# A change to a kernel

A Trainium2 kernel in Tile. Each change is traced through the code before it is run; then its result is given, and at the end why.

## The inputs

From the reference program:

~~~python
D_MODEL = 1024
BATCH = 1
SEQ = 256
DEPTH = 2
PLE_DIM = 256
Q_BLOCK = 128
RNN_WIDTH = 512
RNN_BLOCKS = 8
CONV_WIDTH = 4
LRU_C = 8.0
DSA_HEADS = 8
DSA_HEAD_DIM = 64
IDX_HEADS = 4
IDX_DIM = 64
DSA_TOPK_MAX = 256
MLA_HEADS = 16
MLA_Q_LORA = 512
MLA_KV_LORA = 256
MLA_NOPE = 64
MLA_ROPE = 32
MLA_V = 64
ROPE_BASE = 10000.0
D_FF = 4 * D_MODEL
DN_ALPHA = (2 * DEPTH) ** 0.25
DN_BETA = (8 * DEPTH) ** -0.25
LN_EPS = 1e-5
RMS_EPS = 1e-6
N_EVEN = (DEPTH + 1) // 2
N_ODD = DEPTH // 2
EVEN_SPLITS = (RNN_WIDTH, RNN_WIDTH, DSA_HEADS * DSA_HEAD_DIM, DSA_HEAD_DIM, DSA_HEAD_DIM,
               IDX_HEADS * IDX_DIM, IDX_DIM, IDX_HEADS)
EVEN_IN = sum(EVEN_SPLITS)
EVEN_MIX = RNN_WIDTH + DSA_HEADS * DSA_HEAD_DIM
MLA_DOWN = MLA_Q_LORA + MLA_KV_LORA + MLA_ROPE
MLA_MIX = MLA_HEADS * MLA_V
MIX_WIDTH = D_MODEL // 2
RET_HEAD_DIM = 128
RET_HEADS = MIX_WIDTH // RET_HEAD_DIM
RET_CHUNK = 128
RWKV_HEAD_DIM = 64
RWKV_HEADS = MIX_WIDTH // RWKV_HEAD_DIM
AAA_LORA = 64
def setup_inputs(seed=0):
    out = dict(first_inputs(seed))
    for name, value in second_inputs(seed + 1).items():
        if name != "x":
            out[name + "_2"] = value
    return out
def setup_inputs(seed=0):
    import zlib
    import numpy as np
    out = dict(_drawn_inputs(seed))
    spreads = {}
    factors = {'hy_conv_b': 5.038,
     'hy_ga_b': 8.0,
     'hy_gx_b': 8.0,
     'mla_q_norm': 8.0,
     'mla_kv_norm': 8.0,
     'norm1_g_2': 3.151,
     'norm2_g_2': 3.28,
     'final_norm_g_2': 8.563,
     'b_gate_2': 8.0,
     'ret_gn_g_2': 8.0,
     'rwkv_k_k_2': 32.28,
     'rwkv_k_a_2': 4.115,
     'rwkv_gn_g_2': 31.327,
     'b_router_group_2': 7.672,
     'b_router_expert_2': 14.646}
    for name, (base, spread) in spreads.items():
        noise = np.random.default_rng([zlib.crc32(name.encode()), seed]).standard_normal(out[name].shape)
        drawn = base * np.exp(spread * noise) if base else spread * noise
        out[name] = __import__('jax').numpy.asarray(drawn.astype(out[name].dtype))
    for name, factor in factors.items():
        out[name] = (out[name] * factor).astype(out[name].dtype)
    return out
~~~

## The kernel

This version passes the check below. Parts that the changes do not touch are left out, as marked.

~~~python
import math
from contextlib import ExitStack
import numpy as np
import concourse.bass as bass
import concourse.tile as tile
from concourse import mybir
FT = mybir.dt.float32
FR = mybir.dt.float32r
BF = mybir.dt.bfloat16
I32 = mybir.dt.int32
U32 = mybir.dt.uint32
AF = mybir.ActivationFunctionType
OP = mybir.AluOpType
AX = mybir.AxisListType
ENG = mybir.EngineType
PSUM = bass.MemoryType.PSUM
T = 256
D = 1024
L = 2
ALPHA = 4.0 ** 0.25
NEG = -1.0e30
VECS = [
    ("ln1_g", 16), ("ln1_b", 16), ("ln2_g", 16), ("ln2_b", 16),
    ("hy_conv_w", 16), ("hy_conv_b", 4), ("hy_ga_b", 4), ("hy_gx_b", 4), ("hy_lambda", 4),
    ("mla_q_norm", 4), ("mla_kv_norm", 2),
    ("c_2", 8), ("norm1_g_2", 16), ("norm2_g_2", 16), ("final_norm_g_2", 8),
    ("b_ada_2", 96), ("b_gate_2", 48), ("ret_gn_g_2", 8), ("rwkv_mu_2", 28),
    ("rwkv_w0_2", 8), ("rwkv_a0_2", 8), ("rwkv_k_k_2", 8), ("rwkv_k_a_2", 8),
    ("rwkv_r_k_2", 8), ("rwkv_gn_g_2", 8), ("conv_w_2", 24),
]
VOFF = {}
_o = 0
for _n, _k in VECS:
    VOFF[_n] = (_o, _k)
    _o += _k
NVEC = _o
CSIZE = [("ident", 128), ("cz", 128), ("freq", 1), ("bd1", 128), ("rst", 256),
         ("mga", 128), ("xm", 384), ("x0t", 64), ("i2", 64), ("tri", 128), ("io", 64)]
COFF = {}
_o = 0
for _n, _k in CSIZE:
    COFF[_n] = (_o, _k)
    _o += _k
NCON = _o
def constants():
    f = np.float32
    c = {n: np.zeros((128, k), f) for n, k in CSIZE}
    c["ident"][:] = np.eye(128)
    s = np.arange(128)
    c["cz"][:] = np.where(s[None, :] <= s[:, None], 0.0, NEG)
    t = np.arange(T)
    rel = (t[None, :] - s[:, None] - 128).astype(f)
    freq = f(10000.0) ** (-np.arange(0, 32, 2, dtype=f) / f(32))
    ang = t.astype(f)[None, :] * freq.astype(f)[:, None]
    i = s % 16
    rope = np.stack([np.cos(ang)[i], np.sin(ang)[i] * np.where((s % 32) < 16, -1.0, 1.0)[:, None]], axis=1)
    dec = np.zeros((128, 4, T), f)
    for h in range(4):
        lg = math.log1p(-2.0 ** (-5.0 - h))
        dist = t[None, :] - s[:, None]
        dec[:, h] = np.where(dist >= 0, np.exp(lg * np.maximum(dist, 0)), 0.0) * 128.0 ** -0.5
    c["freq"][:, 0] = (f(10000.0) ** (-np.arange(64, dtype=f) / f(64)))[s % 64]
    c["bd1"][:] = (s[:, None] // 64) == (s[None, :] // 64)
    c["rst"][:] = np.where(t % 64 == 0, 0.0, 1.0)[None, :]
    u = s % 64
    v = np.arange(64)
    c["mga"][:, :64] = u[:, None] < v[None, :]
    c["mga"][:, 64:] = u[:, None] <= v[None, :]
    for b in range(6):
        n = 2 ** b
        c["xm"][:, b * 64:(b + 1) * 64] = ((u[:, None] // (2 * n)) == (v[None, :] // (2 * n))) \
            & ((u[:, None] // n) % 2 == 1) & ((v[None, :] // n) % 2 == 0)
    c["x0t"][:] = ((v[None, :] // 2) == (u[:, None] // 2)) & (v[None, :] % 2 == 1) & (u[:, None] % 2 == 0)
    c["i2"][:] = u[:, None] == v[None, :]
    c["tri"][:] = s[:, None] < s[None, :]
    c["io"][:] = v[None, :]
    return {"con": np.concatenate([c[n] for n, _ in CSIZE], axis=1), "rope": rope.astype(f), "dec": dec, "rel": rel}
def tiled(w, kc):
    w = np.asarray(w)
    *lead, r, c = w.shape
    n = 1024 // kc
    w = np.concatenate([w, np.zeros((*lead, r, -c % (2 * n)), np.float32)], axis=-1)
    w = w.reshape(*lead, r // (kc * 128), kc, 128, -1, 2, n)
# ... lines 84 to 91 left out
def layout(a):
    g = {}
    g["vec"] = np.concatenate(
        [np.asarray(a[n]).reshape(-1, 128) for n, _ in VECS], axis=0).T
    g.update(constants())
# ... lines 97 to 114 left out
    order = [4 * (2 * (rc // 2) + o // 2) + 2 * (rc % 2) + o % 2 for rc in range(4) for o in range(4)]
    r = w[:, order, 64:].reshape(512, 2, 256)
    rot = np.concatenate([w[:, order, 80:], w[:, order, 64:80]], axis=2).reshape(512, 2, 256)
# ... lines 118 to 138 left out
    for n in ("w_exp_gate", "w_exp_up"):
        g[n] = rowwise(a[n + "_2"], 4, 512)[:, :, :, 0]
    g["w_exp_down"] = rowwise(a["w_exp_down_2"], 4, 512)[:, :, 0]
# ... lines 142 to 149 left out
class Prog:
    def __init__(self, ctx, tc, g, out):
        self.tc, self.nc, self.g, self.out = tc, tc.nc, g, out
        nc = self.nc
        self.down = self.ple = self.r = None
        self.sums = None
        self.fine = False
        self.cst = ctx.enter_context(tc.tile_pool(name="cst", bufs=1))
        self.wp = ctx.enter_context(tc.tile_pool(name="wp", bufs=7))
        self.ps = ctx.enter_context(tc.tile_pool(name="ps", bufs=8, space=PSUM))
        self.sm = ctx.enter_context(tc.tile_pool(name="sm", bufs=4))
# ... lines 161 to 164 left out
        w, w1 = (self.wp.tile([128, 2048], FT, name="w", tag="w") for _ in range(2))
# ... lines 166 to 173 left out
    def consts(self):
# ... lines 175 to 184 left out
        self.modc = self.cst.tile([128, L, 48], FT, name="modc")
# ... lines 186 to 196 left out
    def enter(self, phase):
# ... lines 198 to 201 left out
        if phase == "dense":
            self.ap = self.rp = self.pool("ap_dense")
            self.sp = self.pool("sp_dense", 3)
            self.slots = {"t4": 16, "t2": 10, "t1": 8}
        elif phase == "mix":
# ... lines 207 to 210 left out
            self.slots = {"t4": 7, "h4": 4, "r4": 9, "t2": 8, "t1": 6}
        else:
# ... lines 213 to 216 left out
            self.slots = {"t4": 4, "t2": 2, "t1": 4}
    def pool(self, name, bufs=1, right=False):
        p = self.tc.tile_pool(name=name, bufs=bufs, reuse_waits="tile", side="right" if right else "left")
        return (self.right if right else self.stack).enter_context(p)
    def open_ring(self):
# ... lines 222 to 225 left out
        self.turn = 0
# ... lines 227 to 237 left out
    def v(self, n, a, k=1):
        o, _ = VOFF[n]
# ... lines 240 to 242 left out
    def table(self, func, after=None):
        junk = self.sm.tile([128, 1], FT, name="junk", tag="junk", bufs=1)
        e = self.eps[1e-5]
        self.nc.scalar.activation(junk, e if after is None else after, func, bias=e, scale=0.0)
    def bank(self):
        return self.ps.tile([128, 512], FT, name="bank", tag="bank")
    def t4(self, name, dt=FT, tag="t4"):
        pool = self.rp if tag == "r4" else self.ap
        return pool.tile([128, 1024], dt, name=name, tag=tag, bufs=self.slots[tag])
    def t2(self, name, dt=FT):
        return self.rp.tile([128, 512 * 4 // mybir.dt.size(dt)], dt, name=name, tag="t2", bufs=self.slots["t2"])
    def t1(self, name, dt=FT):
        return self.ap.tile([128, 256 * 4 // mybir.dt.size(dt)], dt, name=name, tag="t1", bufs=self.slots["t1"])
    def q4(self, name, dt=FT, tag="t4"):
        return self.t4(name, dt, tag).rearrange("p (c t) -> p c t", c=4)
    def r4(self, name, dt=FT):
        return self.q4(name, dt, "r4")
    def act(self, name, n=8, dt=FT, tag="t4"):
# ... lines 261 to 268 left out
    def wsplit(self, src, kc, fresh=False, pool=False):
        nc = self.nc
        h = self.t4("fh", FR) if fresh else self.sp.tile([128, 1024], FR, name="wh", tag="wh")
        hv = h.rearrange("p (c n) -> p c n", c=kc)
        nc.scalar.activation(hv, src, AF.Copy)
        l = self.t4("fl", FR) if fresh else self.sp.tile([128, 1024], FR, name="wl", tag="wl")
        lv = l.rearrange("p (c n) -> p c n", c=kc)
        (nc.gpsimd if fresh or pool else nc.vector).tensor_tensor(lv, src, hv.bitcast(FT), op=OP.subtract)
# ... lines 277 to 279 left out
        self.nc.vector.tensor_tensor(l, src, h.bitcast(FT), op=OP.subtract)
# ... lines 281 to 287 left out
    def gemm(self, *a, **k):
        for _ in self.gemm_steps(*a, **k):
            pass
    def gemm_steps(self, ap, kc, c0, nblk, x, evac, fresh=False, pool=(), first=None):
        tb = 2048 // kc // 128
        xb = max(1, 1024 // kc // 128)
        for j in range(0, nblk, tb):
            nb = min(tb, nblk - j)
            v = first.pop(0) if first else self.wload(ap, kc, 0, c0 * kc // 2048 + j // tb, -(-nb // xb))
# ... lines 297 to 323 left out
    def weave(self, main, side, rate, endless=False):
        res, credit = [None, None], 0.0
        live = True
        while live:
            units = None
            try:
                units = next(main)
# ... lines 331 to 333 left out
            while side and (credit > 0 or not (live or endless)):
                try:
                    credit -= next(side)
# ... lines 337 to 339 left out
    def beside(self, main, side):
        res, need, live = [None, None], 0.0, [True, True]
        while live[0] or live[1]:
            if live[0] and (need <= 0 or not live[1]):
                try:
                    need += next(main)
# ... lines 346 to 349 left out
            elif live[1]:
                try:
                    n = next(side)
# ... lines 353 to 358 left out
    def partial(self, z, n, pre=None):
        nc = self.nc
        ps = self.bank()
# ... lines 362 to 367 left out
        s = self.t1("part")
        nc.vector.tensor_copy(s[:m], ps[:m, :T])
        return s[:m], m
    def rstd_tokens(self, sq, n, eps, fill=lambda n: None, units=0, out=None):
        s, m = self.partial(sq, n)
        fill(units)
        return self.rstd_end(s, m, n, eps, out)
    def rstd_sums(self, sums, n, eps, out=None):
        s = self.t1("part")
# ... lines 377 to 380 left out
        ps = self.bank()
# ... lines 382 to 392 left out
    def rstd(self, sq, n, eps, fill=lambda n: None, units=(0, 0)):
        r = self.by_token(self.rstd_tokens(sq, n, eps, fill, units[0]))
        fill(units[1])
        return r
    def rms(self):
        r, self.r = self.r, None
        if r is None:
            r = self.rstd_tokens(self.squares(self.x), 8, 1e-6)
        return r
    def squares(self, z, tag="t4"):
        o = Act([self.q4("sq", tag=tag) for _ in z.q])
        for a, b in zip(o.q, z.q):
            for h in (0, 2):
                self.nc.scalar.activation(a[:, h:h + 2], b[:, h:h + 2], AF.Square)
        return o
    def bc(self, r):
        return r[:, None, :].to_broadcast([128, 4, T])
    def layer_norm(self, z, gname, bname, i, y, h=None, l=None, fill=lambda n: None, n=(0, 0, 0, 0), pre=None, post=None):
        nc = self.nc
        with self.ordered():
# ... lines 413 to 417 left out
            sq = Act([self.q4("sq") for _ in z.q])
# ... lines 419 to 436 left out
            if h is None:
                self.r = self.rstd_tokens(sq, 8, 1e-6, lambda n: (self.ada_take(), fill(n)), n[4])
# ... lines 439 to 441 left out
    def start(self):
        nc = self.nc
        self.xh, self.xl = self.act("xh", 8, FR), self.act("xl", 8, FR)
# ... lines 445 to 450 left out
    def softmax_pair(self, lg, n, scale, hs=2):
# ... lines 452 to 455 left out
        p = (self.t1 if hs * n <= T else self.t2)("pr")[:, :hs * n].rearrange("p (h n) -> p h n", h=hs)
# ... lines 457 to 464 left out
    def pv_pair(self, p0, p1, v, outh, outl):
# ... lines 466 to 473 left out
        ta = self.t2("pta").rearrange("p (u t) -> p u t", u=2)
        nc.vector.tensor_copy(ta, a)
        tb = self.t1("ptb").rearrange("p (u t) -> p u t", u=2)
# ... lines 477 to 487 left out
    def hy_index(self, iq, ikv, vt, mask):
        nc = self.nc
        ps = self.bank()
# ... lines 491 to 496 left out
        for i in range(2):
            n = 128 * (i + 1)
            isc = self.t1("isc")
            ps = [self.bank().rearrange("p (u t) -> p u t", u=2) for _ in range(2)]
# ... lines 501 to 506 left out
            for u in range(2):
                r = self.t2("rl").rearrange("p (u t) -> p u t", u=2)
                nc.scalar.activation(r[:, :, :n], ps[u][:, :, :n], AF.Relu)
                rl.append(r)
# ... lines 511 to 518 left out
            c3 = self.t1("c3")[:, :128]
# ... lines 520 to 530 left out
            mb = self.t1("mb", BF)
            nc.vector.tensor_copy(mb[:, :n], isc[:, :n])
            mask.append(mb)
    def hy_recurrent(self, xr, gy, mh, ml):
# ... lines 535 to 543 left out
        for wn, bn in (("hy_ga_w", "hy_ga_b"), ("hy_gx_w", "hy_gx_b")):
            w = self.t2(wn).rearrange("p (c d) -> p c d", c=4)
# ... lines 546 to 553 left out
            sg.append(o)
# ... lines 555 to 586 left out
    def hy_attention(self, qq, kk, slp, rel, mask, vt, mh, ml):
        nc = self.nc
        def logits(hq):
            pr = {}
            for i in range(2):
                n = 128 * (i + 1)
                lg = [self.bank().rearrange("p (u t) -> p u t", u=2) for _ in range(2)]
# ... lines 594 to 622 left out
    def hybrid(self):
# ... lines 624 to 626 left out
        kk = self.t1("kk")
# ... lines 628 to 646 left out
        for _ in range(2):
            next(steps)
        self.consts()
        for _ in range(2):
            next(steps)
        vt = self.t1("vt")[:, :136].rearrange("p (i c) -> p i c", i=2)
# ... lines 653 to 655 left out
        rel = self.t1("rel", BF)[:, :T]
        relf = self.t1("relf")
        nc.scalar.dma_start(relf, g["rel"])
        nc.vector.tensor_copy(rel, relf)
        slp = self.t2("slp", BF).rearrange("p (h t) -> p h t", h=8)
        for h in range(8):
            nc.vector.tensor_scalar(slp[:, h], self.identb, 8.0 * 2.0 ** -(h + 1), None, op0=OP.mult)
        mh, ml = self.act("mh", 8, FR), self.act("ml", 8, FR)
# ... lines 664 to 669 left out
    def mla_start(self):
        dn = self.act("dn")
        self.down = dn, self.gemm_steps(self.g["mla_w_down"], 8, 0, 8, (self.xh, self.xl), self.to_act(dn), True)
        next(self.down[1])
    def mla(self):
        nc, g = self.nc, self.g
        rope = self.t2("rope").rearrange("p (c t) -> p c t", c=2)
        nc.scalar.dma_start(rope, g["rope"])
        cos, sin = rope[:, 0], rope[:, 1]
        if not self.down:
            self.mla_start()
            next(self.down[1])
        dn, down = self.down
        part = {}
        self.ada_end()
        for _ in range(3):
            next(down)
        self.weave(self.mla_norm(part, "mla_kv_norm", dn, 0, 2), down, 1.0)
        kr = self.t1("kr")
# ... lines 689 to 726 left out
        mh, ml = self.act("mh", 8, FR), self.act("ml", 8, FR)
        czb = self.t1("czb", BF)[:, :128]
        nc.vector.tensor_copy(czb, self.c("cz"))
        up = self.gemm_steps(g["mla_w_uq"], 4, 0, 16, part["mla_q_norm"], evac)
        for _ in range(8):
            next(up)
        def side():
            yield from up
            yield from self.ada_side()
        def logits(hq):
            pr = {}
            for i in range(2):
                n = 128 * (i + 1)
                qs = slice(i * 128, (i + 1) * 128)
                lg = [self.bank().rearrange("p (u t) -> p u t", u=2) for _ in range(2)]
# ... lines 742 to 761 left out
        def attention():
            last = None
            for hq in range(5):
                if hq == 2:
                    for _ in up:
# ... lines 767 to 780 left out
    def mla_norm(self, part, name, dn, c0, n):
# ... lines 782 to 788 left out
        h, l = self.q4("lh", FR), self.q4("ll", FR)
# ... lines 790 to 801 left out
    def mix_out(self, w, m):
        nc = self.nc
        def evac(j, n, ps):
            xs = self.x.two(j, n)
            nc.vector.scalar_tensor_tensor(xs, xs, ALPHA, ps[:, :n * T], op0=OP.mult, op1=OP.add)
        for k, _ in enumerate(self.gemm_steps(w, 8, 0, 8, m, evac)):
            if k == 1:
                self.ple_parts()
    def ple_load(self, i):
        pt = self.t2("pt").rearrange("p (c t) -> p c t", c=2)
        self.nc.scalar.dma_start(pt, self.g["pT"][i].rearrange("p (c t) -> p c t", c=2))
        self.ple = i, pt
    def ple_parts(self):
        i, pt = self.ple
        pth = self.t2("pth", FR).rearrange("p (c t) -> p c t", c=2)
        ptl = self.t2("ptl", FR).rearrange("p (c t) -> p c t", c=2)
# ... lines 818 to 820 left out
        for half in w:
            h, l = (self.t4("pw", FR).rearrange("p (c n) -> p c n", c=2) for _ in range(2))
            self.split(half, h, l)
            ws.append((h, l))
        self.ple = ws, (Act([pth]), Act([ptl]))
    def ple_units(self, sums):
        ws, x = self.ple
        self.ple = None
        for j in range(8):
            if j % 2 == 0:
                sums.append(self.bank())
            self.mm3(sums[-1][:, j % 2 * T:(j % 2 + 1) * T], *ws[j // 4], j % 4 * 128, *x, 2)
            yield
    def mlp(self, i):
        nc, g = self.nc, self.g
        h, hh, hl = self.act("h"), self.act("hh", 8, FR), self.act("hl", 8, FR)
# ... lines 837 to 841 left out
        def fill(n):
            for _ in range(n):
                next(units, None)
        def first(q):
            rh, rl = self.act("rh", 8, FR), self.act("rl", 8, FR)
            def evac(j, n, ps):
                r = self.t2("sg")
# ... lines 849 to 856 left out
        ahead = first(0)
        self.layer_norm(self.x, "ln1_g", "ln1_b", i, h, hh, hl, fill, (1, 5, 1, 1), lambda: next(ahead[2]))
        fill(8)
        e = self.act("e")
        for k, ps in enumerate(sums):
            nc.scalar.activation(e.two(2 * k), ps, AF.Copy)
        xs = self.x.two
        def evac_g(j, n, ps):
            s = self.t2("sg")
            nc.scalar.activation(s[:, :n * T], ps[:, :n * T], AF.Sigmoid)
            nc.vector.tensor_tensor(e.two(j, n), e.two(j, n), s[:, :n * T], op=OP.mult)
            nc.vector.scalar_tensor_tensor(xs(j, n), h.two(j, n), ALPHA, e.two(j, n), op0=OP.mult, op1=OP.add)
        acc = [self.bank() for _ in range(4)]
# ... lines 870 to 878 left out
        for q in range(4):
            rh, rl, steps = first(q) if q else ahead
            if done:
                for _ in range(2):
                    next(steps)
                second(*done)
            for _ in steps:
# ... lines 886 to 889 left out
        for j in range(4):
            nc.vector.tensor_tensor(xs(2 * j, 2), xs(2 * j, 2), acc[j], op=OP.add)
        if i == 0:
            self.xh, self.xl = self.act("xh", 8, FR), self.act("xl", 8, FR)
            self.layer_norm(self.x, "ln2_g", "ln2_b", i, self.x, self.xh, self.xl, self.ada_fill, (1, 5, 2, 3), self.mla_start,
                            lambda: next(self.down[1]))
# ... lines 896 to 909 left out
    def setup_second(self):
# ... lines 911 to 922 left out
        pi = self.t1("pi", I32)
        nc.sync.dma_start(pi, self.g["pos"].to_broadcast([128, T]))
        ang = self.t1("ang")
# ... lines 926 to 928 left out
        for j in (0, 1):
            k = self.t1("turns")
# ... lines 931 to 934 left out
            r = self.t1("angr")
# ... lines 936 to 962 left out
    def ada_fill(self, n):
        for _ in range(n):
            next(self.ada_gen, None)
    def ada_take(self):
        self.ada_end()
        if self.ada_sums:
            self.ada_fill(self.ada_done % 1 != 0)
            first, ps = self.ada_sums
            r = self.t1("adr")
# ... lines 972 to 974 left out
    def ada_end(self):
        if self.ada_last:
# ... lines 977 to 982 left out
            b, _ = VOFF["b_ada_2"]
            two = lambda a: a.rearrange("p (s u) -> p s u", u=2)
            self.nc.vector.tensor_tensor(two(self.modc.rearrange("p l j -> p (l j)")[:, o]),
# ... lines 986 to 992 left out
    def ada_side(self):
        while True:
            self.ada_fill(2)
            yield 0.5
    def mod_gain(self, l, which):
        m = self.modc[:, l, which * 24:which * 24 + 24]
# ... lines 999 to 1002 left out
    def rms_split(self, l, r, h, lo):
        nc = self.nc
        gn, m = self.mod_gain(l, 0)
        for k in range(9):
            if k < 8:
                y = self.t1("rmy")
# ... lines 1009 to 1014 left out
    def head_rstd(self, sq, ones, nh, eps, units, scale=1.0, clamp=None):
        nc = self.nc
        ps = self.bank()
        for c in range(4):
            nc.tensor.matmul(ps[32 * c:32 * c + 32, :T], ones[:, 0:128:4], sq[:, c], start=True, stop=True)
        r = self.t1("hr")
# ... lines 1021 to 1027 left out
        out = [self.bank().rearrange("p (c t) -> p c t", c=2) for _ in range(2)]
# ... lines 1029 to 1035 left out
    def head_mean(self, y, ones):
        out = [self.bank().rearrange("p (c t) -> p c t", c=2) for _ in range(2)]
# ... lines 1038 to 1040 left out
    def head_norm(self, y, ones, nh, scale, eps, units, tag="t4"):
# ... lines 1042 to 1052 left out
    def rwkv(self, l, x):
# ... lines 1054 to 1057 left out
        dst[12], dst[13] = self.t1("wa"), self.t1("gd")
# ... lines 1059 to 1065 left out
        for k, _ in enumerate(self.gemm_steps(g["w_in"][l], 8, 2048, 14, x, evac, True)):
# ... lines 1067 to 1071 left out
        lora = self.t2("lora")
        sc.dma_start(lora, g["lora"][l])
        glora = self.t2("glora")
# ... lines 1075 to 1077 left out
        pb = [[self.bank() for _ in range(2)] for _ in range(2)]
# ... lines 1079 to 1123 left out
        be, et = av, pi
# ... lines 1125 to 1149 left out
    def rwkv_chunks(self, b, kr, be, et, vv, pend, Y):
# ... lines 1151 to 1157 left out
        bvk = v5(self.t4("bvk", tag="r4"))
        tok = []
        for src in (None, be, et, vv):
# ... lines 1161 to 1168 left out
            else:
                tok.append(v4(self.t2("tok")))
                sc.activation(tok[-1], ps, AF.Copy)
        tb, tE, tv = tok
        gab = []
        for src in (be, et):
            ps = [v4(self.bank()) for _ in range(2)]
# ... lines 1176 to 1183 left out
            o = v5(self.t4("gab", tag="r4"))
# ... lines 1185 to 1187 left out
            gab.append(o)
# ... lines 1189 to 1200 left out
        X, XT = P8(self.t2("X")), P8(self.t2("XT"))
# ... lines 1202 to 1206 left out
        for lev in range(1, 5):
            t = each(lambda n, p: (gaf[p, n, :64], X[p, n]))
            tm = P8(self.t2("tm"))
# ... lines 1210 to 1216 left out
        ps = P8(self.bank())
# ... lines 1218 to 1220 left out
        tm = P8(self.t2("tm"))
# ... lines 1222 to 1224 left out
        ps = P8(self.bank())
# ... lines 1226 to 1237 left out
        nw = v5(self.t4("nw", tag="r4"))
# ... lines 1239 to 1246 left out
        def bypar(skip, *fns):
            out = []
            for par in range(2):
# ... lines 1250 to 1258 left out
                out.append(ps)
# ... lines 1260 to 1266 left out
        N0 = cht(self.t2("N0"))
# ... lines 1268 to 1271 left out
        MT = cht(self.t2("MT"))
# ... lines 1273 to 1277 left out
        RT = cht(self.t2("RT"))
# ... lines 1279 to 1289 left out
        for c in range(1, 4):
# ... lines 1291 to 1298 left out
            if c < 3:
                Z2 = self.t1("Z")[:, :128].rearrange("p (h t) -> p h t", h=2)
# ... lines 1301 to 1305 left out
    def parts(self, y, tag="t4"):
        h, l = self.q4("yh", FR, tag), self.q4("yl", FR, tag)
        self.split(y, h, l)
        return Act([h]), Act([l])
    def retention(self, l, x):
# ... lines 1311 to 1317 left out
        def rotate(t, b):
            s = t[:, 2 * b:2 * b + 2]
            r = self.t2("rot").rearrange("p (c t) -> p c t", c=2)
# ... lines 1321 to 1325 left out
        vt = self.t4("rvt").rearrange("p (i c) -> p i c", i=2)
        ps = [self.bank() for _ in range(2)]
# ... lines 1328 to 1346 left out
    def retain(self, l, q, k, vt, sg):
# ... lines 1348 to 1353 left out
        def weights(h):
            s0 = self.bank()
            te.matmul(s0[:, :T], k[:, h, :128], q[:, h], start=True, stop=True)
            te.matmul(s0[:, T:T + 128], k[:, h, 128:], q[:, h, 128:], start=True, stop=True)
            p.append(self.t2("rp"))
            ve.tensor_tensor(p[h][:, :T], s0[:, :T], dec[:, h], op=OP.mult)
            ve.tensor_tensor(p[h][:, T:T + 128], s0[:, T:T + 128], dec[:, h, :128], op=OP.mult)
        weights(0)
        for h in range(4):
            if h < 3:
                weights(h + 1)
# ... lines 1365 to 1401 left out
        ps = self.bank()
# ... lines 1403 to 1409 left out
    def route_sums(self, l, j):
# ... lines 1411 to 1414 left out
        sq = [self.t1("rsq") for _ in range(2)]
# ... lines 1416 to 1423 left out
    def route_logits(self):
# ... lines 1425 to 1427 left out
        s, w = self.t1("part"), self.t1("lgt")
        ve.tensor_copy(w, lg[:, :T])
        ve.tensor_copy(s, sums[:, :T])
        ps = self.bank()
# ... lines 1432 to 1440 left out
    def route(self, pv, cr, r):
# ... lines 1442 to 1468 left out
        posm = sm("posm", 2, 32)
# ... lines 1470 to 1473 left out
        ps = self.bank()
# ... lines 1475 to 1479 left out
        ve.scalar_tensor_tensor(posm, pv, 1.0, mm, op0=OP.add, op1=OP.mult)
        ve.tensor_scalar(posm, posm, -1.0, None, op0=OP.add)
        return posm, (o12, mm, *parts)
# ... lines 1483 to 1492 left out
    def route_weights(self, o12, mm, nm, w12, x4):
# ... lines 1494 to 1496 left out
        wt, pg = sm("wt", 2, 32), sm("pg", 2)
# ... lines 1498 to 1501 left out
        for i in range(2):
            ve.tensor_scalar(wt[:, i], o12[:, i, 0], w12[:, i, 0:1], None, op0=OP.mult)
            ve.scalar_tensor_tensor(wt[:, i], o12[:, i, 1], w12[:, i, 1:2], wt[:, i], op0=OP.mult, op1=OP.add)
# ... lines 1505 to 1507 left out
        most = sm("most", 1)
        ve.tensor_reduce(most, pn, axis=AX.X, op=OP.max)
        mi = sm("mosti", 1, dt=I32)
        ve.tensor_copy(mi, most)
        return wt, mi
    def xtile(self):
        t = self.turn % (7 + 7 + 3)
        self.turn += 1
# ... lines 1516 to 1519 left out
        return self.ring2.tile([128, 2048], FT, name="xw2", tag="xw2")
    def xload(self, ap):
        half = []
        for h in range(2):
            t = self.xtile()
            self.nc.sync.dma_start(t, ap[h])
            half.append(t.rearrange("p (c n) -> p c n", n=512))
        return half
    @staticmethod
    def rows(half):
        return lambda k: half[k // 4][:, k % 4]
    def choice(self, woh):
# ... lines 1532 to 1535 left out
        s = self.t1("cs")
        w = self.sm.tile([128, 1], FT, name="sw", tag="sw", bufs=8)
        nc.scalar.activation(s, pc[:, :T], AF.Copy, accum_out=w)
        ct = self.t1("ct", FR)
        nc.vector.tensor_scalar(ct, s, 0.0, None, op0=OP.not_equal)
        return ct, w
    def expert_in(self, ps, o, xk, w):
        for k in range(8):
            for h in range(2):
                self.nc.tensor.matmul(ps[64 * h:64 * h + 64, o:o + 256], xk(k), w(k)[:, h * 256:(h + 1) * 256],
                                      start=k == 0 and o == 0, stop=k == 7, skip_group_check=True)
    def expert_act(self, ps, sw):
        nc = self.nc
        s = self.t1("es")
        nc.scalar.activation(s, ps[:, :256], AF.Silu)
        m = self.t1("em")
# ... lines 1552 to 1555 left out
        ht = self.t1("eh")
        nc.vector.tensor_copy(ht, pt[:, :256])
        return ht
    def expert_out(self, ht, wd, combine=None, add=None):
        nc = self.nc
        py = self.bank()
        pv = py.rearrange("p (f n) -> p f n", f=2)
        y = self.t4("ey", FR)
        yv = y.rearrange("p (f c n) -> p f c n", f=2, c=2)
        def out(c, f):
            p = pv[64 * c:64 * c + 64, f]
            nc.scalar.activation(yv[:64, f, c], p, AF.Copy)
            nc.vector.tensor_tensor(yv[64:, f, c], p, yv[:64, f, c].bitcast(FT), op=OP.subtract)
        for f in range(2):
            for n in range(4):
                h, b = n // 2, n % 2
                if combine and f and n == 2:
                    combine(y, 0)
                for c in range(2):
                    nc.tensor.matmul(pv[64 * c:64 * c + 64, f], ht[:, b * 128 + h * 64:b * 128 + h * 64 + 64],
                                     wd[f][:, 2 * h + b, c * 256:(c + 1) * 256], start=n == 0 and f == 0, stop=n == 3,
                                     skip_group_check=True)
            if combine:
                if f:
                    add(0)
                for c in range(2):
                    out(c, f)
        if combine:
            combine(y, 1)
            add(1)
        else:
            for c in range(2):
                out(c, slice(0, 2))
        return y
    def moe(self, l):
        nc, g = self.nc, self.g
        te, ve, sc = nc.tensor, nc.vector, nc.scalar
        if not self.sums:
            if not self.router_parts:
                self.router(l)
            for j in range(0, 6, 2):
                self.route_sums(l, j)
        gn, m, cr = self.router_parts
        G = 4
        io = self.c("io")
        def modulate(out, src, k):
            if k % 2:
                ve.tensor_scalar(out, src, gn[:, k:k + 1], m[:, k:k + 1], op0=OP.mult, op1=OP.add)
            else:
                sc.activation(out, src, AF.Identity, bias=m[:, k:k + 1], scale=gn[:, k:k + 1])
        def onehot(eg):
            oh = self.t2("oh", FR).rearrange("p (i e s) -> p i e s", i=2, e=G)
            es = slice(eg * G, eg * G + G)
            for i in range(2):
                ve.tensor_tensor(oh[:, i], posm[:, i, es, None].to_broadcast([128, G, 64]),
                                 io[:, None, :].to_broadcast([128, G, 64]), op=OP.is_equal)
            return oh
        def weighted(eg, oh):
            woh = self.t4("woh").rearrange("p (i e c s) -> p i e c s", i=2, e=G, c=2)
            es = slice(eg * G, eg * G + G)
            for i in range(2):
                for c in range(2):
                    nc.gpsimd.tensor_tensor(woh[:, i, :, c], oh[:, i].bitcast(FT),
                                            wt[:, i, es, None].to_broadcast([128, G, 64]), op=OP.mult)
            return [lambda i, e=e: woh[:, i, e].rearrange("p c s -> p (c s)") for e in range(G)]
        def gather(oh, parts):
            xg = [self.t4("xg").rearrange("p (k s) -> p k s", k=4) for _ in range(2)]
            pss = {}
            for n, ks in enumerate(parts):
                for k2, part in ks:
                    if k2 not in pss:
                        pss[k2] = self.bank().rearrange("p (k s) -> p k s", k=2)
                    for u in range(2):
                        k = 2 * k2 + u
                        for i in range(2):
                            te.matmul(pss[k2][:, u], tok[i][part][:, k * 128:(k + 1) * 128],
                                      oh[:, i].rearrange("p e s -> p (e s)"), start=part == u == i == 0,
                                      stop=part == i == 1, skip_group_check=True)
                    if part:
                        for u in range(2):
                            k = 2 * k2 + u
                            modulate(xg[k // 4][:, k % 4], pss[k2][:, u], k)
            return xg
        with self.ordered():
            self.table(AF.Sqrt, self.x[5][:, :1])
            self.route_sums(l, 6)
            logits, r = self.route_logits()
            self.enter("moe")
            tok = [[self.ap.tile([128, 1024], FR, name=f"tok{i}{k}", tag=f"tok{i}{k}") for k in range(2)]
                   for i in range(2)]
            full = self.t4("full")
            xt = []
            for b in range(2):
                for i in range(2):
                    ps = self.bank()
                    for k in range(4):
                        te.transpose(ps[:, k * 128:(k + 1) * 128], self.x[4 * b + k][:, i * 128:(i + 1) * 128],
                                     self.ident)
                    xt.append((ps, r[:, i:i + 1], *(t[:, b * 512:(b + 1) * 512] for t in tok[i]), full[:, i * 512:(i + 1) * 512]))
            self.ada_fill(2)
            for ps, ri, h, lo, f in xt:
                sc.activation(h, ps, AF.Copy, scale=ri)
            for ps, ri, h, lo, f in xt[:2]:
                sc.activation(f, ps, AF.Copy, scale=ri)
                nc.gpsimd.tensor_tensor(lo, f, h.bitcast(FT), op=OP.subtract)
            self.ada_take()
            posm, chosen = self.route(logits, cr, r)
            oh = onehot(0)
            for ps, ri, h, lo, f in xt[2:]:
                ve.scalar_tensor_tensor(lo, ps, ri, h.bitcast(FT), op0=OP.mult, op1=OP.subtract)
            xg = gather(oh, [[(k2, part) for k2 in range(4)] for part in range(2)])
# ... lines 1667 to 1672 stand in the diff
                if e:
                    oh = onehot(e // G)
# ... lines 1675 to 1699 stand in the diff
            def combine(y, f):
                for j in range(4 * f, 4 * f + 4):
                    self.combine(acc, j, y, state[1], False, True)
            def add(f):
                for j in range(4 * f, 4 * f + 4):
                    ve.scalar_tensor_tensor(self.x[j], acc[j // 2][:, (j % 2) * T:(j % 2 + 1) * T], gate[:, j:j + 1],
                                            self.x[j], op0=OP.mult, op1=OP.add)
                    if j % 4 == 0:
                        sq[f] = self.q4("rsq")
                    sc.activation(sq[f][:, j % 4], self.x[j], AF.Square)
                    if f:
                        for k in (j - 4, j):
                            te.matmul(sums[32 * (j % 4):32 * (j % 4) + 32, :T], self.ones[:, :32],
                                      sq[k // 4][:, k % 4], start=k < 4, stop=k >= 4)
# ... lines 1714 to 1720 stand in the diff
        if not stop:
            self.tc.keep_in_program_order(ins)
    def crowded(self, l, tok, posm, wt, most, gate, modulate):
# ... lines 1724 to 1730 stand in the diff
                wts = []
                for n in ("w_exp_gate", "w_exp_up", "w_exp_down"):
                    half = []
                    for h in range(2):
                        w = self.ring.tile([128, 2048], FT, name="xw", tag="xw").rearrange("p (c n) -> p c n", c=4)
                        rows = g[n][l, bass.ds(e, 1), h]
                        nc.sync.dma_start(w, rows.rearrange("e p (c n) -> p (e c) n", c=4))
                        half.append(w)
                    wts.append(half)
                sel = self.sm.tile([128, 32], FT, name="xsel", tag="xsel", bufs=1)
                ve.tensor_scalar(sel, self.c("io")[:, :32], ev, None, op0=OP.is_equal)
                pe = self.sm.tile([128, 2, 2, 32], FT, name="xpe", tag="xpe", bufs=1)
                for k, src in enumerate((posm, wt)):
                    ve.tensor_tensor(pe[:, k], src, sel[:, None, :].to_broadcast([128, 2, 32]), op=OP.mult)
                pw = self.sm.tile([128, 2, 2], FT, name="xpw", tag="xpw", bufs=1)
                ve.tensor_reduce(pw, pe, axis=AX.X, op=OP.add)
                ve.tensor_scalar(ev, ev, 1.0, None, op0=OP.add)
                for b in range(1, T // 64):
                    ve.tensor_scalar(pw[:, 0], pw[:, 0], -64.0, None, op0=OP.add)
                    oh = self.t1("xoh", FR)[:, :128].rearrange("p (i s) -> p i s", i=2)
                    woh = self.t1("xwoh").rearrange("p (i s) -> p i s", i=2)
                    for i in range(2):
                        ve.tensor_scalar(oh[:, i], self.c("io"), pw[:, 0, i:i + 1], None, op0=OP.is_equal)
                        for c in range(2):
                            ve.tensor_scalar(woh[:, i, 64 * c:64 * c + 64], oh[:, i].bitcast(FT), pw[:, 1, i:i + 1],
                                             None, op0=OP.mult)
                    xg = self.t2("xxg").rearrange("p (k s) -> p k s", k=8)
                    ps = self.bank().rearrange("p (k s) -> p k s", k=8)
                    for k in range(8):
                        n = 0
                        for i in range(2):
                            for part in tok[i]:
                                te.matmul(ps[:, k], part[:, k * 128:(k + 1) * 128], oh[:, i], start=n == 0, stop=n == 3)
                                n += 1
                    for k in range(8):
                        modulate(xg[:, k], ps[:, k], k)
                    ct, sw = self.choice(lambda i: woh[:, i])
                    ps = self.bank()
                    for o in range(2):
                        self.expert_in(ps, o * 256, lambda k: xg[:, k], self.rows(wts[o]))
                    y = self.expert_out(self.expert_act(ps, sw), wts[2])
                    for j in range(0, 8, 2):
                        ps = self.bank()
                        for u in range(2):
                            te.matmul(ps[:, u * T:(u + 1) * T], y[:, (j + u) * 128:(j + u + 1) * 128], ct,
                                      start=True, stop=True)
# ... lines 1777 to 1783 stand in the diff
            r = self.by_token(self.rms())
            for k in range(8):
                nc.vector.scalar_tensor_tensor(self.x[k], self.x[k], self.v("final_norm_g_2", k), r,
                                               op0=OP.mult, op1=OP.mult)
    def mix(self, l):
        nc, g = self.nc, self.g
        with self.ordered():
            r = self.rms()
            self.enter("mix")
            x = hh, hl = self.act("hh", 8, FR, "h4"), self.act("hl", 8, FR, "h4")
            steps = self.rwkv(l, x)
            next(steps)
            r = self.by_token(r)
            self.ada_fill(2)
            self.rms_split(l, r, hh, hl)
            next(steps)
        merged = self.act("merged")
        def gate(i):
            gt = self.act("gt")
            def evac(j, n, ps):
                for u in range(n):
                    nc.scalar.activation(gt[j + u], ps[:, u * T:(u + 1) * T], AF.Sigmoid,
                                         bias=self.v("b_gate_2", l * 24 + i * 8 + j + u), scale=1.0)
            yield from self.gemm_steps(g["w_gate"][l], 8, i * 1024, 8, x, evac)
            return gt
        def branch(i, y, gt, first):
            def evac(j, n, ps):
                t = gt.two(j, n)
                if first:
                    nc.vector.tensor_tensor(merged.two(j, n), t, ps[:, :n * T], op=OP.mult)
                else:
                    nc.vector.tensor_tensor(t, t, ps[:, :n * T], op=OP.mult)
                    nc.gpsimd.tensor_tensor(merged.two(j, n), merged.two(j, n), t, op=OP.add)
            yield from self.gemm_steps(g["w_branch"][l, i], 4, 0, 8, y, evac)
        def rest():
            y2 = yield from self.conv(l, x)
            yield from branch(2, y2, (yield from gate(2)), True)
            y0, g0 = yield from self.beside((yield from self.retention(l, x)), gate(0))
            yield from branch(0, y0, g0, False)
            return (yield from gate(1))
        def first():
            for n in range(1000):
                try:
                    units = next(steps)
                except StopIteration as e:
                    return e.value
                if n < 4:
                    self.ada_fill(2)
                yield units
        self.fine = True
        with self.tc.manual_schedule(engines={ENG.PE}):
            y1, g1 = self.weave(first(), rest(), .89)
        self.fine = False
        self.open_ring()
        for _ in branch(1, y1, g1, False):
            pass
        self.ada_until(24 * l + 23)
        mh, ml = self.act("mh", 8, FR), self.act("ml", 8, FR)
        for a, b, c in zip(merged.q, mh.q, ml.q):
            self.split(a, b, c)
        self.router(l)
        gate1 = self.modc[:, l, 16:24]
        def evac_o(j, n, ps):
            for u in range(n):
                nc.vector.scalar_tensor_tensor(self.x[j + u], ps[:, u * T:(u + 1) * T], gate1[:, j + u:j + u + 1],
                                               self.x[j + u], op0=OP.mult, op1=OP.add)
            if j < 6:
                self.route_sums(l, j)
        self.gemm(g["w_o"][l], 8, 0, 8, (mh, ml), evac_o)
def program(ctx, tc, g, out, stages=("hy", "mlp0", "mla", "mlp1", "mix0", "moe0", "mix1", "moe1", "fin")):
    p = Prog(ctx, tc, g, out)
    p.enter("dense")
    p.start()
    if "hy" not in stages:
        p.consts()
        p.setup_ada()
        p.setup_second()
    for s in stages:
        if s == "ada":
            p.ada_until(48)
# ... lines 1864 to 1877 left out
def kernel(**inputs):
    import concourse.bacc as _bacc
    from concourse.bass_utils import run_bass_kernel_spmd as _run
# ... lines 1881 to 1891 left out
~~~

## The check

Each version is built for the chip and then run in the instruction-level simulator with its race detector on. The run must end, and the outputs must be finite and agree with the reference within bounds. A version can fail by a data race, a semaphore race, a deadlock, NaN or inf, wrong values, a read of memory that it has not written, or a refusal by the build. The simulator fills memory that was never written with NaN and refuses most reads of bytes that still belong to an earlier tile. Tile gives a tile its slot at its first write; tiles of one tag take their slots in the order in which the code first writes them, while other ready work may be reordered; a deadlock over slots is found when the kernel is built.

## Change 1, to the kernel above

~~~diff
--- before.py
+++ after.py
@@ -1667,6 +1667,20 @@
         self.ada_end()
         wt, most = self.route_weights(*chosen)
         acc = [self.bank() for _ in range(4)]
+        gate = self.modc[:, l, 40:48]
+        order = []
+        for e in range(32):
+            down = [("down", e - 1)] if e else []
+            order += [("gate", e), *down, ("up", e)] if e < 31 else [("gate", e), ("up", e), *down]
+        order = iter(order + [("down", 31)])
+        ahead = []
+        def load():
+            n, e = next(order)
+            ahead.append(self.xload(g["w_exp_" + n][l, e]))
+        def weights():
+            if not ahead:
+                load()
+            return ahead.pop(0)
         state = None
         for e in range(32):
             if e % G == 0:
@@ -1675,25 +1689,24 @@
                     xg = gather(oh, [[(k2, part)] for k2 in range(4) for part in range(2)])
                 wohs = weighted(e // G, oh)
             xs = lambda k, xg=xg, a=e % G * 64: xg[k // 4][:, k % 4, a:a + 64]
-            wg = self.rows(self.xload(g["w_exp_gate"][l, e]))
             ps = self.bank()
-            self.expert_in(ps, 0, xs, wg)
+            self.expert_in(ps, 0, xs, self.rows(weights()))
             if e == 31:
-                wu = self.rows(self.xload(g["w_exp_up"][l, e]))
-                self.expert_in(ps, 256, xs, wu)
+                self.expert_in(ps, 256, xs, self.rows(weights()))
             if state:
-                wd = self.xload(g["w_exp_down"][l, e - 1])
-                y = self.expert_out(state[0], wd)
+                y = self.expert_out(state[0], weights())
             if e < 31:
-                wu = self.rows(self.xload(g["w_exp_up"][l, e]))
-                self.expert_in(ps, 256, xs, wu)
+                self.expert_in(ps, 256, xs, self.rows(weights()))
             if state:
                 for j in range(8):
                     self.combine(acc, j, y, state[1], e == 1)
+            if e == 9:
+                while self.turn % 17:
+                    load()
+                self.crowded(l, tok, posm, wt, most, gate, modulate)
             ct, sw = self.choice(wohs[e % G])
             state = self.expert_act(ps, sw), ct
-        gate = self.modc[:, l, 40:48]
-        wd = self.xload(g["w_exp_down"][l, 31])
+        wd = weights()
         with self.ordered():
             self.table(AF.Sqrt, state[0][:, :1])
             sums, sq = self.bank(), {}
@@ -1714,7 +1727,6 @@
             self.expert_out(state[0], wd, combine, add)
             self.r = self.rstd_sums(sums, 8, 1e-6)
         self.router_parts = None
-        self.crowded(l, tok, posm, wt, most, gate, modulate)
     def combine(self, acc, j, y, ct, start, stop=False):
         ins = self.nc.tensor.matmul(acc[j // 2][:, (j % 2) * T:(j % 2 + 1) * T], y[:, j * 128:(j + 1) * 128], ct,
                                     start=start and j % 2 == 0, stop=stop, skip_group_check=True)
@@ -1724,7 +1736,7 @@
         nc, g, tc = self.nc, self.g, self.tc
         te, ve, sc = nc.tensor, nc.vector, nc.scalar
         n = nc.values_load(most[0:1, 0:1], min_val=0, max_val=T)
-        with tc.If(n > 64, preferred_fallthrough_block=False):
+        with tc.If(n > 64):
             ev = self.sm.tile([128, 1], FT, name="ev", tag="ev", bufs=1)
             ve.memset(ev, 0.0)
             with tc.For_i(0, 32, 1) as e:
@@ -1777,7 +1789,6 @@
                         for u in range(2):
                             ve.scalar_tensor_tensor(self.x[j + u], ps[:, u * T:(u + 1) * T], gate[:, j + u:j + u + 1],
                                                     self.x[j + u], op0=OP.mult, op1=OP.add)
-            self.rstd_tokens(self.squares(self.x), 8, 1e-6, out=self.r)
     def final(self):
         nc = self.nc
         with self.ordered():
~~~

### Trace

1. Hunks, in order.
 - Hunk 1 moves `gate = self.modc[:, l, 40:48]` ahead of the expert loop. It adds the iterator `order`, the list `ahead`, and the functions `load` and `weights`.
 - Hunk 2 replaces the direct `xload` calls by `weights()`. At `e == 9` it prefetches until `self.turn % 17` is 0 and then calls `self.crowded(...)`. It touches the ring tags, 8 PSUM banks, t4, t2, t1 and `self.x`. The last `wd` also comes from `weights()`.
 - Hunk 3 drops the call of `crowded` at the end of `moe`.
 - Hunk 4 drops `preferred_fallthrough_block=False` from the `tc.If`.
 - Hunk 5 drops the recomputation `rstd_tokens(..., out=self.r)` inside `crowded`.

2. Does the iterator hand out weights in the order in which they are used? For e=0, `down` is empty, so the order is gate0, up0, and the loop asks for gate and up with `state` None. For e=1 it is gate1, down0, up1; the loop does `expert_in(0)`, `expert_out`, `expert_in(256)`. For e=31 the list gives gate31, up31, down30, and the `if e == 31` branch takes up before down. The final `("down", 31)` serves `wd`. The total is 32+32+32 = 96 loads for 96 requests, so `next(order)` never runs dry. The names "gate", "up" and "down" form the existing keys.

3. Prefetch count. By the end of `expert_in` at e=9 the loads are 2 + 9*3 = 29, which is 58 tiles. The counter is set by `self.turn = 0` in `open_ring`. If the loads between `open_ring` and here (`w_branch`, `w_o`, router) do not go through `xtile`, turn is 58 and 58 % 17 = 7. Five loads bring it to 68 = 4*17. They are gate10, down9, up10, gate11, down10: ten tiles at t = 7..16. After the call, e=10 takes gate10, down9, up10, then e=11 takes gate11, down10, and `ahead` is empty before up11. The FIFO is right.

4. Can those ten tiles starve `crowded`? It takes six `self.ring.tile(..., tag="xw")` per iteration. The body of `xtile` is left out except for `% (7 + 7 + 3)` and the last return from `ring2` (the 3). If t = 0..6 is `ring`, its last tiles are numbers 51..57, ending with up9, and each has its reader before the If. The ten prefetched tiles then lie in the other seven and the three of `ring2`, so the loop finds `ring` free. If t = 7..13 were `ring`, all seven would be held by readers after the loop, a cycle. The printed lines do not settle which. Turn 58 stands exactly at the end of the first group of seven, and the `while` stops exactly where that group would come round again, which agrees with the first reading. This stays the main open risk.

5. Can the ten prefetches themselves get slots? Tiles 58..67 replace numbers 41..50, which belong to loads 20..25 and were read by matmuls of e=6 to e=8. All those readers precede e=9's end, so none of the prefetches waits on later work.

6. PSUM at the call. Live are `acc` (4 banks, partly accumulated) and `ps` of e=9, read later by `expert_act`: five of 8. The bank of `y` for expert 8 was evacuated in `expert_out`. The loop body takes xg's bank, the bank in `choice`, the gate/up bank, the transpose bank, `py`, then four output banks. At most two need to be live together, at `expert_act`, and three are free. No cycle.

7. Do the loop's `start=True` matmuls damage the open sums in `acc`? The Trainium skill's PSUM page says that a first matmul clears the written bits of its own 2 KiB bank in the quadrants it writes, and only that bank. `acc` keeps its four banks until `add`, so no loop tile sits there. At e=10 `combine` with start False adds onto intact bits.

8. SBUF tags in "moe" are t4: 4, t2: 2, t1: 4. Live in t4 at the call are two `xg` and `woh` of group 8..11, which makes three. `y` of expert 8 was last read by the `combine` loop, printed before the `if e == 9`. `crowded` needs one t4 at a time (`ey`), so four suffice. Had the call stood above the combines, five would have been needed.

9. t2: `oh` of group 2 was last read by `weighted`, so `xxg` has a slot. t1: `eh` and `ct` of expert 8 had their last readers in `expert_out` and `combine`; e=9's `choice` and `expert_act` come after the call. So no t1 tile is held across, and the loop has the four it had at the end of `moe`. `xsel`, `xpe`, `xpw` and `ev` have their own tags.

10. Is `gate` written in time? Columns 40:48 are the last third of 16:24-type gates of layer l; `mix` calls `self.ada_until(24 * l + 23)`, `moe` adds `ada_fill(2)` and `ada_take()`, and `self.ada_end()` stands just above. Reading the count as two columns per unit gives 24 units per layer, all written before the loop. The generator's body is left out, but no printed call advances it between the new and old places of the read.

11. Values. `crowded` adds gate times the overflow experts into `self.x[j + u]`. The gather reads `tok`, copied from x before, so later experts see the old tokens. The transposes of x precede the loop. `add` later computes x += gate * acc on the updated x: the same sum in another order, within rounding. Nothing else in the expert loop writes `self.x`.

12. Is the statistic stale after hunk 5? `add` takes `Square` of `self.x[j]` after its own addition, which now includes the overflow, and `rstd_sums(sums, 8, 1e-6)` follows. The deleted recomputation repaired an r computed before the overflow; that need is gone.

13. `modulate` uses `gn` and `m`, unpacked before `self.router_parts = None`. `most`, `posm` and `wt` are all written by `route` and `route_weights` before the loop. The new call is outside both `ordered()` blocks. The `keep_in_program_order` matmuls of `combine` now lie on both sides of the branch; program order agrees with block order. Hunk 4 changes only block placement, not the condition.

14. Engines and operands: no new kind of instruction appears. Prefetch DMAs cross the branch, and Tile creates their waits from the tile accesses.

15. Weighing: order, PSUM, t4 and the norm all close. The riskiest new access is the six `xw` tiles inside the loop while ten tiles are held; it closes by the stop at `self.turn % 17` if `ring` is the first group of seven, and would otherwise deadlock at build. The exact meeting of 58 and 7 favours the former. The forecast is a pass.

Verdict before the run: it passes the check (chance of passing: 77 in 100).

### Result

The version deadlocked.

~~~text
DeadlockException: Deadlock detected!
Tile bank_13266 (needed by I-13221, BassTileConditionalBlock from kernel.py::1739) is waiting for a slot of tag 'bank' (without tag= or offset=, a tile's tag is its name) of pool 'ps' (bufs=8); only 5 of that tag's slots are held (by bank_12201, bank_12202, bank_12203, bank_12204, bank_13112), but this control-flow block can't start until as many are free as its body uses.
Tile w_13969 (needed by I-13970, InstDMACopy from kernel.py::1525) is waiting for a slot of tag 'w' (without tag= or offset=, a tile's tag is its name) of pool 'wp' (bufs=7); all of that tag's slots are held by w_13187, w_13189, w_13191, w_13193, w_13195, w_13197, w_13199.
Tile xw2_14105 (needed by I-14106, InstDMACopy from kernel.py::1525) is waiting for a slot of tag 'xw2' (without tag= or offset=, a tile's tag is its name) of pool 'ring2' (bufs=3); all of that tag's slots are held by xw2_13201, xw2_13203, xw2_13205.
If the tiles on a line above must be live at the same time, raise bufs= for their tag or give some of them another tag.
  line 1898, in kernel: with tile.TileContext(nc) as tc:
~~~

## Trying a fix

The first line of the message is the fault: the conditional block of `crowded` needs slots of `bank`, and five of eight are held. They are the four `acc` tiles, first written by `combine` at e=1 and read only by `add`, and likely the `ps` of e=9. Three free slots do not meet the block's demand, which is not the two of step 6; each pass over b asks for banks many times. The call at `e == 9` set it off. The `w` and `xw2` lines only show the ten prefetched tiles waiting for readers behind the block. The demand is not printed, so freeing `ps` alone may fall short. The call must stand before `acc` is written. `oh` and `xg` of group 0 would similarly hold t2 and t4 slots there, so they move behind it. Turn 7 keeps the ten prefetched tiles out of `ring`.

~~~diff
--- before.py
+++ after.py
@@ -1661,8 +1661,6 @@
             self.ada_take()
             posm, chosen = self.route(logits, cr, r)
-            oh = onehot(0)
             for ps, ri, h, lo, f in xt[2:]:
                 ve.scalar_tensor_tensor(lo, ps, ri, h.bitcast(FT), op0=OP.mult, op1=OP.subtract)
-            xg = gather(oh, [[(k2, part) for k2 in range(4)] for part in range(2)])
         self.ada_end()
         wt, most = self.route_weights(*chosen)
@@ -1682,10 +1680,13 @@
                 load()
             return ahead.pop(0)
+        self.turn = 7
+        while self.turn % 17:
+            load()
+        self.crowded(l, tok, posm, wt, most, gate, modulate)
         state = None
         for e in range(32):
             if e % G == 0:
-                if e:
-                    oh = onehot(e // G)
-                    xg = gather(oh, [[(k2, part)] for k2 in range(4) for part in range(2)])
+                oh = onehot(e // G)
+                xg = gather(oh, [[(k2, part)] for k2 in range(4) for part in range(2)])
                 wohs = weighted(e // G, oh)
             xs = lambda k, xg=xg, a=e % G * 64: xg[k // 4][:, k % 4, a:a + 64]
@@ -1701,8 +1702,4 @@
                 for j in range(8):
                     self.combine(acc, j, y, state[1], e == 1)
-            if e == 9:
-                while self.turn % 17:
-                    load()
-                self.crowded(l, tok, posm, wt, most, gate, modulate)
             ct, sw = self.choice(wohs[e % G])
             state = self.expert_act(ps, sw), ct
~~~

At the new call no `acc`, `xg`, `woh`, `oh`, `eh` or `ct` tile has been written, so the block finds all eight banks and the t4, t2 and t1 slots free. Five loads at turns 7 to 16 fill the seven `w` and three `xw2` slots, leaving `xw` for the six tiles inside. `tok` is copied before `self.x` changes. The remaining risks are left-out routing tiles and DMAs in flight across the branch. A pass is likely. Chance of passing: 77 in 100.

The patched version passed the check.

The run confirms that the deadlock is gone. It was not run on a chip, and neither the moved gather nor `self.turn = 7` was tested alone. "The call must stand before `acc` is written" is too strong: a place after the last `add` also frees those banks. The patch cures the fault for the check and keeps five prefetched loads and the dropped norm. It gives up the place at `e == 9` and group 0's gather inside `ordered()`.

## Why change 1 failed

The rule comes from the message: a control-flow block "can't start until as many are free as its body uses". Free slots are counted for the whole `tc.If(n > 64)` body before it starts, and not bank by bank. By the printed lines, one trip of the `b` loop asks for at least seven banks: one for the gather, one for `expert_in`, `py` and four for output. The block's own number is not printed. It cannot exceed the tag's slots: the three trips ask for at least 21 banks, yet the block builds with eight.

In the kernel before change 1 the call stood after the last `add`, when `acc` was finished.

On a chip. The build stops while the instructions are being ordered, so no program exists and nothing reaches a chip.

The trace in hindsight. Step 6 went wrong. It counted five held and three free correctly, then closed with "At most two need to be live together, at `expert_act`, and three are free. No cycle." It assumed that an `If` can start with as many free slots as are live at once inside it. Step 15 took over that result in "order, PSUM, t4 and the norm all close" and so forecast a pass.

Step 8 used the same live-at-once count for `t4`, with three of four slots held. The message does not name that tag. The patched version also moves the call away from the tiles held there, so whether they would have stopped the build was not shown.

Step 5 says e=6 to e=8; load 20 is gate7, so tiles 41..50 belong to e=7 and e=8. Step 10's "two columns per unit" rests on unprinted code.

Step 4's open risk was not the fault. The message shows the ten tiles in `wp` (seven) and `ring2` (three), as its first reading had it.

To carry over. When a Tile `If` or loop is moved to where tiles of its tags are still held and read afterwards, compare the free slots of each tag with the slots that the whole body uses, not with what is live at once at one point inside it.
